# A change to a kernel

A Trainium2 kernel in Tile for eight cores. Each change is traced through the code before it is run; then its result is given, and at the end why.

## The inputs

From the reference program:

~~~python
D_MODEL = 1024
BATCH = 1
SEQ = 256
DEPTH = 1
CHUNK = 64
D_MIX = D_MODEL
D_CONV = D_MIX // 2
CONV_K = 3
D_SSM = D_MIX - D_CONV
SSM_HEADDIM = 64
SSM_HEADS = D_SSM // SSM_HEADDIM
SSM_GROUPS = 2
SSM_STATE = 128
SSM_CONV_K = 4
D_XBC = D_SSM + 2 * SSM_GROUPS * SSM_STATE
D_IN_PROJ = 3 * D_CONV + D_SSM + D_XBC + SSM_HEADS
N_EXPERTS = 64
TOP_K = 8
N_EXPERT_GROUPS = 8
TOPK_GROUPS = 4
D_EXPERT = 256
D_SHARED = 256
ROUTED_SCALE = 2.5
EPS = 1e-6
kernel_name = "hybrid_conv_ssd_moe_adaln_block"
_drawn_inputs = setup_float32
def setup_float32(seed: int = 0) -> dict:
    key = jax.random.key(0)
    ks = iter(jax.random.split(key, 32))
    L = DEPTH
    def nrm(shape, scale):
        return jax.random.normal(next(ks), shape, jnp.float32) * scale
    x = nrm((BATCH, SEQ, D_MODEL), 1.0)
    c = nrm((BATCH, D_MODEL), 1.0)
    w_ada = nrm((L, D_MODEL, 6 * D_MODEL), 0.5 * D_MODEL ** -0.5)
    b_ada = nrm((L, 6 * D_MODEL), 0.02)
    norm_mix_g = 1.0 + nrm((L, D_MODEL), 0.02)
    w_in = nrm((L, D_MODEL, D_IN_PROJ), D_MODEL ** -0.5)
    conv_a_w = nrm((L, CONV_K, D_CONV), CONV_K ** -0.5)
    ssm_conv_w = nrm((L, SSM_CONV_K, D_XBC), SSM_CONV_K ** -0.5)
    ssm_conv_b = nrm((L, D_XBC), 0.02)
    dt0 = jnp.exp(jax.random.uniform(next(ks), (L, SSM_HEADS), jnp.float32, math.log(1e-3), math.log(1e-1)))
    ssm_dt_bias = dt0 + jnp.log(-jnp.expm1(-dt0))
    ssm_a_log = jnp.log(jax.random.uniform(next(ks), (L, SSM_HEADS), jnp.float32, 1.0, 16.0))
    ssm_d = 1.0 + nrm((L, SSM_HEADS), 0.1)
    ssm_norm_g = 1.0 + nrm((L, D_SSM), 0.02)
    w_out = nrm((L, D_MIX, D_MODEL), D_MIX ** -0.5)
    norm_ffn_g = 1.0 + nrm((L, D_MODEL), 0.02)
    w_router = nrm((L, D_MODEL, N_EXPERTS), D_MODEL ** -0.5)
    router_bias = nrm((L, N_EXPERTS), 0.01)
    we_gate = nrm((L, N_EXPERTS, D_MODEL, D_EXPERT), D_MODEL ** -0.5)
    we_up = nrm((L, N_EXPERTS, D_MODEL, D_EXPERT), D_MODEL ** -0.5)
    we_down = nrm((L, N_EXPERTS, D_EXPERT, D_MODEL), D_EXPERT ** -0.5)
    ws_gate = nrm((L, D_MODEL, D_SHARED), D_MODEL ** -0.5)
    ws_up = nrm((L, D_MODEL, D_SHARED), D_MODEL ** -0.5)
    ws_down = nrm((L, D_SHARED, D_MODEL), D_SHARED ** -0.5)
    norm_final_g = 1.0 + nrm((D_MODEL,), 0.02)
    return {"x": x, "c": c, "w_ada": w_ada, "b_ada": b_ada, "norm_mix_g": norm_mix_g,
            "w_in": w_in, "conv_a_w": conv_a_w, "ssm_conv_w": ssm_conv_w, "ssm_conv_b": ssm_conv_b,
            "ssm_dt_bias": ssm_dt_bias, "ssm_a_log": ssm_a_log, "ssm_d": ssm_d, "ssm_norm_g": ssm_norm_g,
            "w_out": w_out, "norm_ffn_g": norm_ffn_g, "w_router": w_router, "router_bias": router_bias,
            "we_gate": we_gate, "we_up": we_up, "we_down": we_down,
            "ws_gate": ws_gate, "ws_up": ws_up, "ws_down": ws_down, "norm_final_g": norm_final_g}
def setup_float32(seed=0):
    import zlib
    import numpy as np
    out = dict(_drawn_inputs(seed))
    spreads = {}
    factors = {}
    for name, (base, spread) in spreads.items():
        noise = np.random.default_rng([zlib.crc32(name.encode()), seed]).standard_normal(out[name].shape)
        drawn = base * np.exp(spread * noise) if base else spread * noise
        out[name] = __import__('jax').numpy.asarray(drawn.astype(out[name].dtype))
    for name, factor in factors.items():
        out[name] = (out[name] * factor).astype(out[name].dtype)
    return out
def setup_inputs():
    return {k: jnp.asarray(v).astype(jnp.bfloat16) for k, v in setup_float32(0).items()}
~~~

## The kernel

This version passes the check below.

~~~python
from concourse import mybir
import concourse.bass as bass
F32 = mybir.dt.float32
BF = mybir.dt.bfloat16
I32 = mybir.dt.int32
ALU = mybir.AluOpType
ACTF = mybir.ActivationFunctionType
RG = [list(range(8))]
ALL = ("core_a", "core_b", "hbm")
EPS = 1e-6
def input_shard_spec():
    return {
        "w_out": (None, None, ALL),
        "norm_ffn_g": (None, ALL),
        "norm_final_g": (ALL,),
        "ssm_norm_g": (None, ALL),
        "conv_a_w": (None, None, ALL),
        "ssm_dt_bias": (None, ALL),
        "ssm_a_log": (None, ALL),
        "ssm_d": (None, ALL),
        "we_gate": (None, ALL, None, None),
        "we_up": (None, ALL, None, None),
        "we_down": (None, ALL, None, None),
        "ws_gate": (None, None, ALL),
        "ws_up": (None, None, ALL),
        "ws_down": (None, ALL, None),
    }
def kernel(tc, ins, outs):
    nc = tc.nc
    with (
        tc.sbuf_pool(name="cst", bufs=1) as cst,
        tc.sbuf_pool(name="wrk", bufs=2) as wrk,
        tc.psum_pool(name="ps", bufs=1) as psp,
    ):
        _body(tc, nc, ins, outs, cst, wrk, psp)
def _body(tc, nc, ins, outs, cst, wrk, psp):
    V, A, G, T, S = nc.vector, nc.scalar, nc.gpsimd, nc.tensor, nc.sync
    def sb(shape, dt, name, tag=None):
        return cst.tile(shape, dt, name=name, tag=tag or name)
    banks = [[0, 1, 4, 5, 6], 0]
    def ps(shape, dt=F32, bank=None):
        if bank is None:
            bank = banks[0][banks[1] % len(banks[0])]
            banks[1] += 1
        return psp.tile(shape, dt, name=f"ps{bank}", tag=f"ps{bank}")
    mA_all = sb([128, 8, 2], F32, "mA_all")
    mB_all = sb([128, 8, 4], F32, "mB_all")
    y_all = sb([128, 8, 256], BF, "y_all")
    ss1_all = sb([8, 256], F32, "ss1_all")
    ss2_all = sb([8, 256], F32, "ss2_all")
    uT = sb([128, 8, 256], BF, "u_all")
    lg_all = [sb([128, 8, 64], F32, f"lg_all{b}") for b in range(2)]
    rs_all = [sb([128, 8, 128], BF, f"rs_all{b}") for b in range(2)]
    x2_all = [sb([128, 8, 65], F32, f"x2_all{b}") for b in range(2)]
    def after(later, earlier, sync=True, why="order"):
        cls = mybir.DependencyClass.Sync if sync else mybir.DependencyClass.NoSync
        tc.add_manual_dep(later.ins, earlier.ins.name, mybir.DependencyInfo(cls, mybir.DependencyReason.DATA), reason=why)
        return later
    pid = nc.partition_id()
    grp = pid // 4
    c_sb = sb([128, 8], BF, "c_sb")
    A.dma_start(out=c_sb[:], in_=ins["c"][0, :].rearrange("(p k) -> p k", k=8))
    wada_v = ins["w_ada"][0, :, :].rearrange("(p k) n -> p k n", k=8)
    W = sb([128, 8, 3, 2048], BF, "W")
    wadaA = W[:, 7, 0, :].rearrange("p (k n) -> p k n", n=256)
    S.dma_start(out=wadaA, in_=wada_v[:, :, bass.ds(pid * 256, 256)])
    x_sb = sb([128, 2, 1024], BF, "x_sb", "t4a")
    x_v = ins["x"][0, :, :].rearrange("(b p) d -> p b d", p=128)
    for b in range(2):
        S.dma_start(out=x_sb[:, b, :], in_=x_v[:, b, :])
    cw = W[0:4, 0, 0, 0:1024]
    S.dma_start(out=cw, in_=ins["ssm_conv_w"][0, :, :])
    cbr = W[0:1, 0, 1, 0:1024]
    S.dma_start(out=cbr, in_=ins["ssm_conv_b"][:, :])
    badaA = sb([1, 256], BF, "badaA")
    A.dma_start(out=badaA[:], in_=ins["b_ada"][:, bass.ds(pid * 256, 256)])
    gmix = sb([8, 128], BF, "gmix")
    A.dma_start(out=gmix[:], in_=ins["norm_mix_g"][0, :].rearrange("(k p) -> k p", p=128))
    misc = sb([1, 256], BF, "misc")
    cwa = sb([3, 64], BF, "cwa")
    win = sb([128, 8, 577], BF, "win")
    win_v = ins["w_in"][0, :, :].rearrange("(k p) n -> p k n", p=128)
    S.dma_start(out=win[:, :, 576:577], in_=win_v[:, :, bass.ds(pid + 3072, 1)])
    small = [
        (misc[:, 0:1], ins["ssm_dt_bias"][:, :]),
        (misc[:, 1:2], ins["ssm_a_log"][:, :]),
        (cwa[:], ins["conv_a_w"][0, :, :]),
        (misc[:, 2:3], ins["ssm_d"][:, :]),
        (misc[:, 64:128], ins["ssm_norm_g"][:, :]),
        (misc[:, 128:256], ins["norm_ffn_g"][:, :]),
    ]
    wadaB = [W[:, 7, 1 + i, :].rearrange("p (k n) -> p k n", n=256) for i in range(2)]
    badaB = sb([1, 512], BF, "badaB")
    xs_sl = sb([128, 2, 128], BF, "xs_sl")
    wout = sb([128, 8, 128], BF, "wout")
    wo_v = ins["w_out"][0, :, :].rearrange("(h k p) n -> h p k n", h=2, p=64)
    wr = sb([128, 8, 64], BF, "wr")
    rb = sb([128, 64], BF, "rb")
    gfb = sb([128, 128], BF, "gfb")
    wsg = sb([128, 8, 64], BF, "wsg")
    wsd = sb([32, 1024], BF, "wsd")
    def load_w_in(gate):
        for i, (dst, src, n) in enumerate((
            (256, grp * 128 + 2560, 128),
            (384, grp * 128 + 2816, 128),
            (0, pid * 64 + 512, 64),
            (64, pid * 64 + 2048, 64),
            (128, pid * 64 + 1024, 64),
            (192, pid * 64 + 1536, 64),
            (512, pid * 64, 64),
        )):
            if i == 2:
                for dst_, src_ in small[0:3]:
                    S.dma_start(out=dst_, in_=src_)
            d_ = S.dma_start(out=win[:, :, dst : dst + n], in_=win_v[:, :, bass.ds(src, n)])
            after(d_, gate, True, "exchange first")
    def load_rest():
        for dst_, src_ in small[3:6]:
            S.dma_start(out=dst_, in_=src_)
        for i in range(2):
            S.dma_start(out=wadaB[i], in_=wada_v[:, :, bass.ds(pid * 512 + 2048 + 256 * i, 256)])
        S.dma_start(out=badaB[:], in_=ins["b_ada"][:, bass.ds(pid * 512 + 2048, 512)])
        S.dma_start(out=xs_sl[:], in_=x_v[:, :, bass.ds(pid * 128, 128)])
        S.dma_start(out=wout[0:64, :, :], in_=wo_v[0])
        S.dma_start(out=wout[64:128, :, :], in_=wo_v[1])
        S.dma_start(out=wr[:], in_=ins["w_router"][0, :, :].rearrange("(k p) n -> p k n", p=128))
        S.dma_start(out=rb[:], in_=ins["router_bias"][0:1, :].to_broadcast([128, 64]))
        S.dma_start(out=wsg[:, :, 0:32], in_=ins["ws_gate"][0, :, :].rearrange("(k p) n -> p k n", p=128))
        S.dma_start(out=wsg[:, :, 32:64], in_=ins["ws_up"][0, :, :].rearrange("(k p) n -> p k n", p=128))
    def load_late(gate):
        after(S.dma_start(out=gfb[:], in_=ins["norm_final_g"][:].unsqueeze(0).to_broadcast([128, 128])), gate, True, "exchange first")
        after(S.dma_start(out=wsd[:], in_=ins["ws_down"][0, :, :]), gate, True, "exchange first")
    def load_weights(lo, hi, gate=None):
        for i in range(lo, hi):
            e, j = divmod(i, 3)
            src = ins[("we_gate", "we_up", "we_down")[j]][0, e, :, :].rearrange("(k p) n -> p k n", p=128)
            d_ = S.dma_start(out=W[:, e, j, :].rearrange("p (k n) -> p k n", n=(256, 256, 1024)[j]), in_=src)
            if gate is not None:
                after(d_, gate, True, "exchange first")
    ones = sb([128, 256], BF, "ones")
    V.memset(ones[:], 1.0)
    o512 = sb([8, 128], F32, "o512")
    V.memset(o512[:], 1.0 / 2048)
    o1024 = sb([8, 128], F32, "o1024")
    V.memset(o1024[:], 1.0 / 1024)
    ident = sb([128, 128], BF, "ident")
    G.affine_select(out=ident[:], in_=ones[:, 0:128], pattern=[[1, 128]], compare_op=ALU.is_equal, fill=0.0, base=0, channel_multiplier=-1)
    identf = sb([128, 128], F32, "identf")
    onef = sb([1, 1], F32, "onef")
    V.memset(onef[:], 1.0)
    posm = sb([128, 128], F32, "posm")
    V.memset(posm[:], 0.0)
    G.affine_select(out=posm[:], in_=posm[:], pattern=[[1, 128]], compare_op=ALU.is_ge, fill=1e30, base=0, channel_multiplier=-1)
    tri = sb([128, 256], BF, "tri")
    V.memset(tri[:], 1.0)
    G.affine_select(out=tri[:, 0:128], in_=tri[:, 0:128], pattern=[[1, 128]], compare_op=ALU.is_ge, fill=0.0, base=0, channel_multiplier=-1)
    iot = sb([128, 256], I32, "iot")
    G.iota(iot[:], pattern=[[1, 256]], base=1, channel_multiplier=0)
    iota1 = sb([128, 256], BF, "iota1")
    zero = sb([128, 128], BF, "zero")
    G.memset(zero[:], 0.0)
    epst = sb([128, 1], F32, "epst")
    V.memset(epst[:], EPS)
    LNEXP = "natural_log_exp_and_others"
    A.preload_act_table_set(LNEXP)
    def rsqrt_eps(out, in_, scale=1.0):
        n = in_.shape[0]
        A.activation(out, in_, ACTF.Ln, bias=epst[0:n, :], scale=scale)
        return A.activation(out, out, ACTF.Exp, scale=-0.5)
    def rsqrt_newton(v):
        sh = list(v.shape)
        yi = sb(sh, I32, "nw_i")
        V.tensor_scalar(yi[:], v[:].bitcast(I32), 1, None, ALU.logical_shift_right)
        V.tensor_scalar(yi[:], yi[:], -1, 0x5F3759DF, ALU.mult, ALU.add)
        y = yi[:].bitcast(F32)
        t = sb(sh, F32, "nw_t")
        o = sb(sh, F32, "nw_o")
        for i in range(3):
            V.tensor_tensor(t[:], y, y, ALU.mult)
            V.tensor_tensor(t[:], t[:], v[:], ALU.mult)
            V.tensor_scalar(t[:], t[:], -0.5, 1.5, ALU.mult, ALU.add)
            V.tensor_tensor(o[:], y, t[:], ALU.mult)
            y = o[:]
        return o
    def preload(name, *prev):
        p = A.preload_act_table_set(name)
        for i in prev:
            after(p, i, False, "table order")
    with tc.collective(
        replica_groups=RG,
        shared_outs=[mA_all[:], mB_all[:], y_all[:], ss1_all[:], ss2_all[:], uT[:], lg_all[0][:], lg_all[1][:], rs_all[0][:], rs_all[1][:], x2_all[0][:], x2_all[1][:]],
        sems=11,
    ) as cc:
        s_mA, s_mB, s_y, s_ss2, s_h, s_lg, s_rs0, s_rs1, s_x20, s_x21, s_lg1 = cc.sems
        def warm(n, prev=None, bank=7):
            w_ = ps([128, 256], F32, bank)
            for i in range(n):
                m = T.matmul(w_[:], ones[:, 0:128], ones[:], start=True, stop=True)
                if i == 0 and prev is not None:
                    after(m, prev, False)
            return m
        def modulation(n, w, bias, out, sem, prev=None, bank=None, cprev=None):
            mps = ps([128, 8], F32, bank)
            for j in range(n):
                for k in range(8):
                    mm = T.matmul(mps[:, j : j + 1], w[j // 2][:, k, 128 * (j % 2) : 128 * (j % 2) + 128], c_sb[:, k : k + 1], start=(k == 0), stop=False)
                    if j == 0 and k == 0 and prev is not None:
                        after(mm, prev, False)
                mm = T.matmul(mps[:, j : j + 1], bias[:, 128 * j : 128 * j + 128], ones[0:1, 0:1], start=False, stop=True)
            m = sb([128, n], F32, f"mod{n}")
            m_op = V.tensor_copy(m[:], mps[:, 0:n])
            if cprev is not None:
                after(m_op, cprev, False)
            cc.remote_dma_broadcast_einops(out[:], m[:], remote_sem=sem, repeat="R p f -> S p R f")
            return mm, m_op
        warm(8)
        mA_mm, mA_op = modulation(2, [wadaA], badaA, mA_all, s_mA)
        load_w_in(mA_mm)
        load_rest()
        wdt = W[:, 0, 2, 0:1024].rearrange("p (k m) -> p k m", m=128)
        cws = sb([4, 384], BF, "cws")
        cbh = sb([1, 384], BF, "cbh")
        G.memset(cws[:], 0.0)
        G.memset(cbh[:], 0.0)
        for dst, src, n in ((64, pid * 64, 64), (128, grp * 128 + 512, 128), (256, grp * 128 + 768, 128)):
            G.tensor_copy(cws[:, dst : dst + n], cw[:, bass.ds(src, n)])
        wdt_op = G.tensor_copy(wdt, win[:, :, 576:577].to_broadcast([128, 8, 128]))
        for dst, src, n in ((64, pid * 64, 64), (128, grp * 128 + 512, 128), (256, grp * 128 + 768, 128)):
            cb_op = after(G.tensor_scalar(cbh[:, dst : dst + n], cbr[:, bass.ds(src, n)], 0.5, None, ALU.mult), wdt_op, False)
        load_weights(0, 1)
        vgm = ps([128, 8])
        w_mm = warm(15, mA_mm)
        vgm_mm = after(T.matmul(vgm[:], gmix[:], ident[0:8, 0:8], start=True, stop=True), w_mm, False)
        warm(2, vgm_mm)
        gm = sb([128, 8], F32, "gm")
        V.tensor_copy(gm[:], vgm[:])
        xn = sb([128, 2, 1024], BF, "xn", "t4b")
        xss = sb([128, 2], F32, "xss")
        A.activation(xn[:, 0, :], x_sb[:, 0, :], ACTF.Square, accum_out=xss[:, 0:1])
        V.tensor_tensor_reduce(xn[:, 1, :], x_sb[:, 1, :], x_sb[:, 1, :], 1.0, 0.0, ALU.mult, ALU.add, xss[:, 1:2])
        rstd = sb([128, 2], F32, "rstd")
        rs_op = rsqrt_eps(rstd[:], xss[:], 1.0 / 1024)
        for b in range(2):
            V.tensor_scalar(xn[:, b, :], x_sb[:, b, :], rstd[:, b : b + 1], None, ALU.mult)
        cc.wait_inc(s_mA, 16, acquire=[mA_all[:]])
        mA = mA_all[:].rearrange("p r j -> p (r j)")
        a1 = sb([128, 8], F32, "a1")
        V.scalar_tensor_tensor(a1[:], mA[:, 8:16], 1.0, gm[:], ALU.add, ALU.mult)
        h1 = sb([128, 8, 256], BF, "h1", "t4c")
        h1_ops = []
        pdt = ps([128, 256], F32, 2)
        def dt_part(k, prev):
            return after(T.matmul(pdt[:], wdt[:, k, :], h1[:, k, :], start=(k == 0), stop=(k == 7)), prev, False)
        for k in range(8):
            tp = ps([128, 256], BF)
            for b in range(2):
                tr_mm = T.transpose(tp[:, 128 * b : 128 * b + 128], xn[:, b, 128 * k : 128 * k + 128], ident[:])
            if k not in (1, 3, 6):
                h1_ops.append(V.tensor_scalar(h1[:, k, :], tp[:], a1[:, k : k + 1], mA[:, k : k + 1], ALU.mult, ALU.add))
            else:
                h1a_op = A.activation(h1[:, k, :], tp[:], ACTF.Identity, bias=mA[:, k : k + 1], scale=a1[:, k : k + 1])
        mm = tr_mm
        for k in range(8):
            mm = dt_part(k, mm)
        dt_mm = mm
        vps = ps([128, 32], F32, 7)
        for j in range(3):
            T.matmul(vps[:, 26 + j : 27 + j], cbh[:, 128 * j : 128 * j + 128], ones[0:1, 0:1], start=True, stop=True)
            mm = T.matmul(vps[:, 8 + 4 * j : 12 + 4 * j], cws[:, 128 * j : 128 * j + 128], ident[0:4, 0:4], start=True, stop=True)
            if j == 0:
                after(mm, dt_mm, False)
        after(T.matmul(vps[0:64, 0:3], cwa[:], ident[0:3, 0:3], start=True, stop=True), mm, False)
        mm = T.matmul(vps[:, 20:22], ones[0:1, 0:128], misc[:, 0:2], start=True, stop=True)
        vec = sb([128, 32], F32, "vec")
        vec_op = A.copy(vec[:, 8:22], vps[:, 8:22])
        A.copy(vec[:, 26:29], vps[:, 26:29])
        A.copy(vec[0:64, 9:12], vps[0:64, 0:3])
        after(vec_op, h1a_op, False)
        nexpA = sb([128, 2], F32, "nexpA")
        A.activation(nexpA[:, 0:1], vec[:, 21:22], ACTF.Exp)
        A.activation(nexpA[:, 1:2], nexpA[:, 0:1], ACTF.Copy, scale=-1.0)
        half = sb([128, 1], F32, "half")
        G.memset(half[:], 0.5)
        G.memset(half[0:64, :], 1.0)
        diag = sb([128, 3, 5, 128], BF, "diag")
        def mkdiag(eng, j, i):
            if i == 4:
                return eng.tensor_scalar(diag[:, j, 4, :], ident[:], vec[:, 26 + j : 27 + j], None, ALU.mult)
            return eng.tensor_scalar(diag[:, j, i, :], ident[:], vec[:, 8 + 4 * j + i : 9 + 4 * j + i], half[:] if j == 0 else 0.5, ALU.mult, ALU.mult)
        for j in (1, 2):
            for i in range(5):
                dg_op = mkdiag(V if j == 1 else G, j, i)
        def proj(lhs, bank, prev=None):
            p = ps([128, 256], F32, bank)
            m = lhs(0).shape[-1]
            for k in range(8):
                mm = T.matmul(p[0:m, :], lhs(k), h1[:, k, :], start=(k == 0), stop=(k == 7))
                if k == 0 and prev is not None:
                    after(mm, prev, False)
            return p, mm
        pB, mm = proj(lambda k: win[:, k, 256:384], 3, mm)
        pC, mm = proj(lambda k: win[:, k, 384:512], 4, mm)
        p1, mm = proj(lambda k: win[:, k, 0:128], 5, mm)
        p2, p2_mm = proj(lambda k: win[:, k, 128:256], 6, mm)
        cin = []
        for j in range(3):
            t_ = sb([128, 260], BF, f"cin{j}")
            G.memset(t_[:, 0:4], 0.0)
            cin.append(t_)
        dtr = sb([128, 256], F32, "dtr")
        dta = sb([128, 256], F32, "dta")
        A.activation(dta[:], pdt[:], ACTF.Abs, bias=vec[:, 20:21])
        A.activation(dta[:], dta[:], ACTF.Exp, scale=-1.0)
        ln_op = A.activation(dta[:], dta[:], ACTF.Ln, bias=1.0)
        dtr_op = V.tensor_scalar(dtr[:], pdt[:], vec[:, 20:21], 0.0, ALU.add, ALU.max)
        preload("exp_and_others", ln_op)
        cin1_op = after(V.tensor_copy(cin[1][:, 4:260], pB[:]), dtr_op, False)
        d_op = cin1_op
        dt_b = sb([128, 256], F32, "dt_b")
        after(V.tensor_tensor(dt_b[:], dtr[:], dta[:], ALU.add), d_op, False)
        csb = sb([128, 256], F32, "csb")
        scan_op = V.tensor_tensor_scan(csb[:], ones[:], dt_b[:], 0.0, ALU.mult, ALU.add)
        cneg = sb([128, 2, 128], F32, "cneg")
        cneg_op = G.tensor_tensor(cneg[:], csb[:].rearrange("p (b l) -> p b l", b=2), posm[:].unsqueeze(1).to_broadcast([128, 2, 128]), ALU.add)
        for i in range(5):
            cneg_op = after(mkdiag(G, 0, i), cneg_op, False)
        dcol = sb([128, 4], F32, "dcol")
        djk = sb([128, 128], F32, "djk")
        d_op = scan_op
        for i, (t_, b) in enumerate(((csb, 0), (csb, 1))):
            d_op = after(V.tensor_tensor_reduce(djk[:], t_[:, 128 * b : 128 * b + 128], ident[:], 1.0, 0.0, ALU.mult, ALU.add, dcol[:, 2 + i : 3 + i]), d_op, False)
        after(G.tensor_copy(identf[:], ident[:]), cneg_op, False)
        after(G.tensor_copy(iota1[:], iot[:]), cneg_op, False)
        dc_op = V.tensor_scalar(dcol[:, 2:4], dcol[:, 2:4], nexpA[:, 0:1], None, ALU.mult)
        A.copy(cin[2][:, 4:260], pC[:])
        A.copy(cin[0][64:128, 4:260], p1[64:128, :])
        cc_t = sb([64, 256], F32, "cc_t")
        A.copy(cc_t[:], p1[0:64, :])
        ca_op = V.tensor_tensor(cin[0][0:64, 4:260], cc_t[:], p2[0:64, :], ALU.mult)
        after(ca_op, dc_op, False)
        for i, (t_, b) in enumerate(((dt_b, 0), (dt_b, 1))):
            after(V.tensor_tensor_reduce(djk[:], t_[:, 128 * b : 128 * b + 128], ident[:], 1.0, 0.0, ALU.mult, ALU.add, dcol[:, i : 1 + i]), ca_op, False)
        e0 = sb([128, 256], F32, "dseg0")
        e1 = sb([128, 128], F32, "dseg1")
        A.activation(e0[:, 128:256], csb[:, 128:256], ACTF.Exp, bias=dcol[:, 2:3], scale=nexpA[:, 1:2])
        A.activation(e0[:, 0:128], cneg[:, 0, :], ACTF.Exp, bias=dcol[:, 2:3], scale=nexpA[:, 1:2])
        A.activation(e1[:], cneg[:, 1, :], ACTF.Exp, bias=dcol[:, 3:4], scale=nexpA[:, 1:2])
        cps = {}
        prev = p2_mm
        for j in (1, 2, 0):
            p = ps([128, 256], F32, (2, 0, 1)[j])
            for i in range(4):
                mm = T.matmul(p[:], diag[:, j, i, :], cin[j][:, 1 + i : 257 + i], start=(i == 0), stop=False)
                if i == 0:
                    after(mm, prev, False)
            prev = T.matmul(p[:], diag[:, j, 4, :], ones[:], start=False, stop=True)
            cps[j] = p
        vps2 = ps([128, 32], F32, 5)
        after(T.matmul(vps2[:, 22:23], misc[:, 128:256], ones[0:1, 0:1], start=True, stop=True), prev, False)
        T.matmul(vps2[64:128, 24:25], ones[0:1, 0:64], misc[:, 2:3], start=True, stop=True)
        prev = T.matmul(vps2[64:128, 25:26], misc[:, 64:128], ones[0:1, 0:1], start=True, stop=True)
        th = [sb([128, 256], F32, f"th{j}") for j in range(4)]
        act_c = [sb([128, 256], BF, f"actc{j}") for j in range(3)]
        tanhs = []
        def silu(j):
            lo = 64 if j == 0 else 0
            tanhs.append(A.activation(th[j][lo:128, :], cps[j][lo:128, :], ACTF.Tanh))
            return V.scalar_tensor_tensor(act_c[j][lo:128, :], th[j][lo:128, :], 1.0, cps[j][lo:128, :], ALU.add, ALU.mult)
        silu(1)
        silu(2)
        A.copy(vec[:, 22:23], vps2[:, 22:23])
        A.copy(vec[64:128, 24:25], vps2[64:128, 24:25])
        A.activation(vec[64:128, 25:26], vps2[64:128, 25:26], ACTF.Copy, scale=0.5)
        dsk, ng, gffn = vec[64:128, 24:25], vec[64:128, 25:26], vec[:, 22:23]
        tanhs.append(A.activation(th[3][64:128, :], p2[64:128, :], ACTF.Tanh, scale=0.5))
        sz = sb([128, 256], F32, "sz")
        szn = sb([128, 256], F32, "szn")
        sz_op = V.scalar_tensor_tensor(sz[64:128, :], th[3][64:128, :], 1.0, p2[64:128, :], ALU.add, ALU.mult)
        xs_op = after(silu(0), sz_op, False)
        A.activation(szn[64:128, :], sz[64:128, :], ACTF.Copy, scale=ng)
        xs, Bt, Ct = act_c
        p3 = ps([128, 256], F32, 3)
        def p3_part(ks, prev):
            for k in ks:
                prev = after(T.matmul(p3[0:64, :], win[:, k, 512:576], h1[:, k, :], start=(k == 0), stop=(k == 7)), prev, False)
            return prev
        p3_mm = p3_part(range(3), prev)
        g0 = ps([128, 256], F32, 4)
        after(T.matmul(g0[:], Bt[:, 0:128], Ct[:], start=True, stop=True), p3_mm, False)
        g1p = ps([128, 128], F32, 5)
        p3_mm = g1_mm = T.matmul(g1p[:], Bt[:, 128:256], Ct[:, 128:256], start=True, stop=True)
        p3_mm = p3_part(range(3, 4), g1_mm)
        m0 = sb([128, 256], BF, "m0")
        m1 = sb([128, 128], BF, "m1")
        m0_op = V.tensor_tensor(m0[:], g0[:], e0[:], ALU.mult)
        m1_op = after(V.tensor_tensor(m1[:], g1p[:], e1[:], ALU.mult), m0_op, False)
        dtx = sb([128, 2, 64], BF, "dtx")
        for b in range(2):
            tp = ps([128, 64], BF, (6, 0)[b])
            tp_mm = after(T.transpose(tp[:], xs[64:128, 128 * b : 128 * b + 128], ident[64:128, 64:128]), p3_mm, False)
            V.tensor_scalar(dtx[:, b, :], tp[:], dcol[:, b : b + 1], None, ALU.mult)
        p3_mm = p3_part(range(4, 8), tp_mm)
        cb_t = sb([64, 256], F32, "cb_t")
        preload(LNEXP, *tanhs, A.copy(cb_t[:], p3[0:64, :]))
        yp = ps([128, 256], F32, 1)
        after(T.matmul(yp[64:128, :], dtx[:, 0, :], m0[:], start=True, stop=False), p3_mm, False)
        yp_mm = T.matmul(yp[64:128, 128:256], dtx[:, 1, :], m1[:], start=False, stop=True)
        y_sb = sb([128, 256], BF, "y_sb")
        yv = sb([128, 256], F32, "yv")
        yv_op = V.scalar_tensor_tensor(yv[64:128, :], xs[64:128, :], dsk, yp[64:128, :], ALU.mult, ALU.add)
        ya_op = after(V.tensor_tensor(y_sb[0:64, :], cps[0][0:64, :], cb_t[:], ALU.mult), yv_op, False)
        y_op = V.tensor_tensor(y_sb[64:128, :], yv[64:128, :], szn[64:128, :], ALU.mult)
        after(y_op, ya_op, False)
        cc.remote_dma_broadcast_einops(y_all[:], y_sb[:], remote_sem=s_y, repeat="R p f -> S p R f")
        yvz_op = V.tensor_tensor(yv[64:128, :], yv[64:128, :], sz[64:128, :], ALU.mult)
        ysq = sb([128, 256], BF, "ysq")
        A.activation(ysq[64:128, :], yv[64:128, :], ACTF.Square)
        mB_mm, mB_op = modulation(4, wadaB, badaB, mB_all, s_mB, warm(4, yp_mm), 4, yvz_op)
        ssp = ps([1, 256], F32, 5)
        mB_mm = warm(2, mB_mm)
        ss_mm = after(T.matmul(ssp[:], ones[64:128, 0:1], ysq[64:128, :], start=True, stop=True), mB_mm, False)
        ss1 = sb([1, 256], F32, "ss1")
        ss1_cp = V.tensor_copy(ss1[:], ssp[:])
        cc.remote_dma_broadcast_einops(ss1_all[:], ss1[:], remote_sem=s_y, repeat="R p f -> S (R p) f")
        load_weights(1, 4, ss1_cp)
        xsT = sb([128, 256], F32, "xsT")
        tp = ps([128, 256], BF, 6)
        for b in range(2):
            t_ = T.transpose(tp[:, 128 * b : 128 * b + 128], xs_sl[:, b, :], ident[:])
            after(t_, ss_mm, False)
        w_mm = warm(11, t_)
        after(V.tensor_copy(xsT[:], tp[:]), ss1_cp, False)
        cc.wait_inc(s_mB, 16, acquire=[mB_all[:]])
        mB = mB_all[:].rearrange("p r j -> p (r j)")
        own = sb([128, 4], F32, "own")
        after(V.tensor_copy(own[:], mB.rearrange("p (s c) -> p s c", c=8)[:, 0:4, bass.ds(pid, 1)].squeeze(2)), ss1_cp, False)
        a2 = sb([128, 1], F32, "a2")
        V.scalar_tensor_tensor(a2[:], own[:, 2:3], 1.0, gffn, ALU.add, ALU.mult)
        wra = sb([128, 64], F32, "wra")
        V.tensor_scalar(wra[:], wr[:, bass.ds(pid, 1), :].squeeze(1), a2[:], None, ALU.mult)
        shh = sb([128, 2, 8], BF, "shh")
        after(V.tensor_copy(shh[:, 0, :], mB[:, 8:16]), y_op, False)
        V.tensor_tensor(shh[:, 1, :], mB[:, 8:16], shh[:, 0, :], ALU.subtract)
        dg2 = sb([128, 128], BF, "dg2")
        dsh = sb([128, 2, 8, 128], BF, "dsh", "t4a")[:, 0, :, :]
        for k in range(8):
            G.tensor_scalar(dsh[:, k, :], ident[:], mB[:, 8 + k : 9 + k], None, ALU.mult)
        G.tensor_scalar(dg2[:], ident[:], own[:, 3:4], None, ALU.mult)
        cc.wait_inc(s_y, 32, acquire=[y_all[:], ss1_all[:]])
        rp = ps([128, 256], F32, 1)
        after(T.matmul(rp[:], o512[:], ss1_all[:], start=True, stop=True), w_mm, False)
        rsb = sb([128, 256], F32, "rsb", "dtr")
        rsqrt_eps(rsb[:], rp[:])
        pa = ps([128, 256], F32, 2)
        pb = ps([128, 256], F32, 3)
        for r in range(8):
            T.matmul(pa[:], wout[0:64, r, :], y_all[0:64, r, :], start=(r == 0), stop=(r == 7))
            pb_mm = T.matmul(pb[:], wout[64:128, r, :], y_all[64:128, r, :], start=(r == 0), stop=(r == 7))
        slp = ps([128, 64], F32, 0)
        for i in range(2):
            for k in range(8):
                sl_mm = T.matmul(slp[:], shh[:, i, k : k + 1].to_broadcast([128, 128]), wr[:, k, :], start=(i == 0 and k == 0), stop=(i == 1 and k == 7))
                if i == 0 and k == 0:
                    after(sl_mm, pb_mm, False)
        shc_p = ps([64, 1], F32, 4)
        for i in range(2):
            for k in range(8):
                sl_mm = after(T.matmul(shc_p[:], wsg[:, k, :], shh[:, i, k : k + 1], start=(i == 0 and k == 0), stop=(i == 1 and k == 7)), sl_mm, False)
        shc = sb([64, 1], F32, "shc")
        x1 = sb([128, 256], F32, "x1")
        x1b = sb([128, 256], F32, "x1b", "th2")
        V.scalar_tensor_tensor(x1b[:], pb[:], own[:, 0:1], rsb[:], ALU.mult, ALU.mult)
        V.scalar_tensor_tensor(xsT[:], pa[:], own[:, 0:1], xsT[:], ALU.mult, ALU.add)
        x1_op = V.tensor_tensor(x1[:], x1b[:], xsT[:], ALU.add)
        x1q = sb([128, 256], BF, "x1q")
        A.activation(x1q[:], x1[:], ACTF.Square)
        ssp2 = ps([1, 256], F32, 5)
        ss2_mm = T.matmul(ssp2[:], ones[:, 0:1], x1q[:], start=True, stop=True)
        ss2 = sb([1, 256], F32, "ss2")
        V.tensor_copy(ss2[:], ssp2[:])
        cc.remote_dma_broadcast_einops(ss2_all[:], ss2[:], remote_sem=s_ss2, repeat="R p f -> S (R p) f")
        lgp = ps([128, 2, 64], F32, 6)
        for b in range(2):
            lg_mm = T.matmul(lgp[:, b, :], x1[:, 128 * b : 128 * b + 128], wra[:], start=True, stop=True)
            after(lg_mm, ss2_mm, False)
        for b in range(2):
            lgs = sb([128, 64], F32, f"lgs{b}")
            lgs_op = V.tensor_copy(lgs[:], lgp[:, b, :])
            cc.remote_dma_broadcast_einops(lg_all[b][:], lgs[:], remote_sem=(s_lg, s_lg1)[b], repeat="R p f -> S p R f")
        slog = sb([128, 64], F32, "slog")
        after(V.tensor_copy(slog[:], slp[:]), x1_op, False)
        after(V.tensor_copy(shc[:], shc_p[:]), x1_op, False)
        warm(5, lg_mm)
        u = sb([128, 256], BF, "u")
        u_op = A.activation(u[:], x1[:], ACTF.Copy, scale=a2[:])
        cc.remote_dma_broadcast_einops(uT[:], u[:], remote_sem=s_h, repeat="R p f -> S p R f")
        load_late(lgs_op)
        load_weights(4, 24, lgs_op)
        cc.wait_inc(s_ss2, 16, acquire=[ss2_all[:]])
        rp2 = ps([128, 258], F32, 4)
        for b in range(2):
            T.matmul(rp2[:, 256 + b : 257 + b], ss2_all[:, 128 * b : 128 * b + 128], o1024[:, 0:1], start=True, stop=True)
        rp2_mm = T.matmul(rp2[:, 0:256], o1024[:], ss2_all[:], start=True, stop=True)
        rsb2 = sb([128, 258], F32, "rsb2")
        ln2 = sb([128, 256], F32, "ln2", "csb")
        irb = sb([128, 256], BF, "irb")
        rt2 = rsb2[:, 256:258]
        warm(8, rp2_mm)
        lg = sb([128, 2, 64], F32, "lg")
        sc = sb([128, 2, 64], F32, "sc")
        last = {}
        def order(key, op):
            if key in last:
                after(op, last[key], False)
            last[key] = op
            return op
        act = lambda *a_, **k_: order("act", A.activation(*a_, **k_))
        act(rt2, rp2[:, 256:258], ACTF.Ln, bias=epst[:])
        act(rt2, rt2, ACTF.Exp, scale=-0.5)
        act(ln2[:], rp2[:, 0:256], ACTF.Ln, bias=epst[:])
        for b in range(2):
            cc.wait_inc((s_lg, s_lg1)[b], 16, acquire=[lg_all[b][:]])
            order("dve", V.tensor_reduce(lg[:, b, :], lg_all[b][:].rearrange("p r f -> p f r"), mybir.AxisListType.X, ALU.add))
            order("dve", V.scalar_tensor_tensor(sc[:, b, :], lg[:, b, :], rt2[:, b : b + 1], slog[:], ALU.mult, ALU.add))
            order("dve", V.tensor_scalar(sc[:, b, :], sc[:, b, :], -80.0, None, ALU.max))
            act(sc[:, b, :], sc[:, b, :], ACTF.Exp, scale=-1.0)
            if b == 0:
                act(irb[:], ln2[:, 0:256], ACTF.Exp, scale=0.5)
            act(sc[:, b, :], sc[:, b, :], ACTF.Ln, bias=1.0)
            act(sc[:, b, :], sc[:, b, :], ACTF.Exp, scale=-1.0)
            if b == 0:
                act(rsb2[:, 0:256], ln2[:], ACTF.Exp, scale=-0.5)
        preload("silu_and_others", last["act"])
        cc.wait_inc(s_h, 16, acquire=[uT[:]])
        h2t = sb([128, 2, 1024], BF, "h2t", "t4b")
        for b in range(2):
            for h in range(2):
                tp = ps([128, 512], F32, 2 * b + h)
                for k in range(4 * h, 4 * h + 4):
                    o_ = tp[:, 128 * (k % 4) : 128 * (k % 4) + 128]
                    T.matmul(o_, irb[:, 128 * b : 128 * b + 128], dsh[:, k, :], start=True, stop=False)
                    T.matmul(o_, uT[:, k, 128 * b : 128 * b + 128], ident[:], start=False, stop=True)
                A.activation(h2t[:, b, 512 * h : 512 * h + 512], tp[:], ACTF.Copy, scale=rt2[:, b : b + 1])
        shp = ps([64, 256], F32, 0)
        for k in range(8):
            T.matmul(shp[:], wsg[:, k, :], uT[:, k, :], start=(k == 0), stop=(k == 7))
        shs = sb([64, 256], F32, "shs")
        shid = sb([32, 256], BF, "shid")
        xp = ps([128, 4, 128], F32, 5)
        xp0 = ps([128, 4, 128], F32, 7)
        for h in range(2):
            after(T.matmul(xp0[:, 2 * h : 2 * h + 2, :], zero[:], ones[:], start=True, stop=True), rp2_mm, False)
            after(T.matmul(xp[:, 2 * h : 2 * h + 2, :], zero[:], ones[:], start=True, stop=True), rp2_mm, False)
        banks[0] = [6, 7]
        sel = sb([128, 2, 64], F32, "sel")
        top = sb([128, 16, 8], F32, "top")
        gsc = sb([128, 16], F32, "gsc")
        gtop = sb([128, 2, 8], F32, "gtop")
        pen = sb([128, 16], F32, "pen")
        selm = sb([128, 2, 64], F32, "selm")
        gt = sb([128, 2, 64], F32, "gt")
        etop = sb([128, 2, 8], F32, "etop")
        wsum = sb([128, 2], F32, "wsum")
        mk = sb([128, 2, 8], BF, "mk")
        def best_of_groups(b):
            yield V.tensor_tensor(sel[:, b, :], sc[:, b, :], rb[:], ALU.add)
            for g in range(8):
                yield V.max(top[:, 8 * b + g, :], sel[:, b, 8 * g : 8 * g + 8])
        def choose(b):
            gs_ = slice(8 * b, 8 * b + 8)
            yield V.tensor_tensor(gsc[:, gs_], top[:, gs_, 0], top[:, gs_, 1], ALU.add)
            yield V.max(gtop[:, b, :], gsc[:, gs_])
            yield V.tensor_scalar(pen[:, gs_], gsc[:, gs_], gtop[:, b, 3:4], -1e30, ALU.is_lt, ALU.mult)
            yield V.tensor_tensor(
                selm[:, b, :].rearrange("p (g e) -> p g e", e=8),
                sel[:, b, :].rearrange("p (g e) -> p g e", e=8),
                pen[:, gs_].unsqueeze(2).to_broadcast([128, 8, 8]),
                ALU.add,
            )
            yield V.max(etop[:, b, :], selm[:, b, :])
            yield V.tensor_scalar(mk[:, b, :], selm[:, b, bass.ds(pid * 8, 8)], etop[:, b, 7:8], None, ALU.is_ge)
        for op in best_of_groups(0):
            order("dve", op)
        first = choose(0)
        for n_, op in enumerate(best_of_groups(1)):
            order("dve", op)
            if n_ in (0, 2, 4, 6, 7, 8):
                order("dve", next(first))
        for op in first:
            order("dve", op)
        for op in choose(1):
            mk_op = order("dve", op)
        rkp = ps([128, 4, 8], F32, 1)
        T.matmul(rkp[:, 2, :], tri[:, 128:256], mk[:, 0, :], start=True, stop=False)
        T.matmul(rkp[:, 2, :], tri[:, 128:256], mk[:, 1, :], start=False, stop=True)
        T.matmul(rkp[:, 0, :], tri[:, 0:128], mk[:, 0, :], start=True, stop=True)
        T.matmul(rkp[:, 1, :], tri[:, 128:256], mk[:, 0, :], start=True, stop=False)
        rk_mm = T.matmul(rkp[:, 1, :], tri[:, 0:128], mk[:, 1, :], start=False, stop=True)
        warm(7, rk_mm, 2)
        cnt = sb([1, 10], I32, "cnt")
        V.tensor_scalar(cnt[:, 0:8], rkp[0:1, 2, :], 1.0, 128.0, ALU.max, ALU.min)
        rkm = sb([128, 2, 8], F32, "rkm")
        rkm_op = V.tensor_tensor(rkm[:], rkp[:, 0:2, :], mk[:], ALU.mult)
        gu = ps([128, 4, 128], F32, 4)
        for h in range(2):
            T.matmul(gu[:, 2 * h : 2 * h + 2, :], zero[:], ones[:], start=True, stop=True)
        gown = sb([128, 2, 8], BF, "gown")
        def make(e, base, sr):
            dyn = lambda ap: ap.shape_from_register(sr) if sr is not None else ap
            if isinstance(e, int):
                wslice = lambda j, o, n: W[:, e, j, o : o + n]
                col = lambda t, b: t[:, b, e : e + 1]
            else:
                wslice = lambda j, o, n: W[:, bass.ds(e, 1), j, o : o + n].squeeze(1)
                col = lambda t, b: t[:, b, bass.ds(e, 1)]
            P = wrk.tile([128, 2, 128], BF, name="P")
            xg = wrk.tile([128, 8, 128], BF, name="xg")
            PT = wrk.tile([128, 256], BF, name="PT", bufs=3)
            h_ = wrk.tile([128, 2, 128], BF, name="hid")
            def build():
                for b in range(2):
                    op = V.tensor_scalar(P[:, b, :], iota1[:, base : base + 128], col(rkm, b), None, ALU.is_equal)
                return op
            def gather(h):
                xp_ = xp0 if h == 1 and isinstance(e, int) and e == 0 else xp
                for k in range(4):
                    kk = 4 * h + k
                    for b in range(2):
                        T.matmul(dyn(xp_[:, k, :]), h2t[:, b, 128 * kk : 128 * kk + 128], dyn(P[:, b, :]), start=(b == 0), stop=(b == 1))
                if h == 0:
                    return V.tensor_copy(xg[:, 0:4, :], xp_[:])
                return A.copy(xg[:, 4:8, :], xp_[:])
            def ptmat(prev=None):
                pt = ps([128, 260])
                for b in range(2):
                    T.matmul(pt[:, 256:257], P[:, b, :], col(gown, b), start=(b == 0), stop=(b == 1))
                for b in range(2):
                    T.matmul(pt[:, 128 * b : 128 * b + 128], P[:, b, :], ident[:], start=True, stop=True)
                gs = wrk.tile([128, 1], F32, name="gs")
                gs_op = V.tensor_copy(gs[:], pt[:, 256:257])
                if prev is not None:
                    after(gs_op, prev, False)
                V.tensor_scalar(PT[:], pt[:, 0:256], gs[:], None, ALU.mult)
            def gateup():
                for j in range(2):
                    for f in range(2):
                        for k in range(8):
                            T.matmul(dyn(gu[:, 2 * j + f, :]), wslice(j, 256 * k + 128 * f, 128), dyn(xg[:, k, :]), start=(k == 0), stop=(k == 7))
                s_ = wrk.tile([128, 2, 128], BF, name="sg")
                A.activation(s_[:], gu[:, 0:2, :], ACTF.Silu)
                return V.tensor_tensor(h_[:], s_[:], gu[:, 2:4, :], ALU.mult)
            y = wrk.tile([128, 1024], BF, name="y")
            def down():
                for h in range(2):
                    yp_ = ps([128, 512])
                    for k in range(2):
                        T.matmul(yp_[:], h_[:, k, :], wslice(2, 1024 * k + 512 * h, 512), start=(k == 0), stop=(k == 1))
                    if h == 0:
                        V.tensor_copy(y[:, 0:512], yp_[:])
                    else:
                        A.copy(y[:, 512:1024], yp_[:])
            def scatter(t0, t1, last, first=False):
                for d in range(8):
                    T.matmul(acc[d // 2][:, d % 2, t0:t1], y[:, 128 * d : 128 * d + 128], PT[:, t0:t1], start=(first and d % 2 == 0), stop=last, skip_group_check=True)
            return build, gather, ptmat, gateup, down, scatter
        def finish_routing(xg_op):
            for b in range(2):
                after(
                    V.scalar_tensor_tensor(gt[:, b, :], selm[:, b, :], etop[:, b, 7:8], sc[:, b, :], ALU.is_ge, ALU.mult, accum_out=wsum[:, b : b + 1]),
                    xg_op, False,
                )
            V.reciprocal(wsum[:], wsum[:])
            for b in range(2):
                g_op = V.tensor_scalar(gown[:, b, :], gt[:, b, bass.ds(pid * 8, 8)], wsum[:, b : b + 1], 2.5, ALU.mult, ALU.mult)
            return g_op
        def shared_hidden(prev):
            shg = sb([64, 256], F32, "shg", "cc_t")[0:32, :]
            A.activation(shg, shs[0:32, :], ACTF.Silu, bias=shc[0:32, :])
            shu = sb([64, 256], F32, "shu", "cb_t")[0:32, :]
            after(V.tensor_scalar(shu, shs[32:64, :], shc[32:64, :], None, ALU.add), prev, False)
            V.tensor_tensor(shid[:], shu, shg, ALU.mult)
        acc = []
        st = []
        for i in range(10):
            if i < 8:
                n = T.value_load(cnt[0:1, i : i + 1], min_val=1, max_val=128)
                sr = T.shape_register(i)
                T.move_shape([sr], [[(1, n)]])
                st.append(make(i, 0, sr))
                p_op = st[i][0]()
                xg_op = st[i][1](0)
                if i == 0:
                    after(V.tensor_tensor(shs[:], shp[:], rsb2[0:64, 0:256], ALU.mult), p_op, False)
                    st[i][1](1)
                    cmx = sb([1, 1], F32, "cmx")
                    cx_op = V.tensor_reduce(cmx[:], rkp[0:1, 2, :], mybir.AxisListType.X, ALU.max)
                    V.tensor_copy(cnt[:, 8:9], cmx[:])
                    after(cx_op, p_op, False)
                    finish_routing(xg_op)
                    warm(5, None, 2)
            if 2 <= i:
                st[i - 2][4]()
            if 1 <= i < 9:
                hid_op = st[i - 1][3]()
            if i == 1:
                st[0][2](hid_op)
                warm(3, None, 2)
            if i == 2:
                shared_hidden(hid_op)
            if i < 8:
                if i > 0:
                    st[i][1](1)
                    st[i][2]()
            if i == 1:
                warm(3, None, 3)
                acc.extend(ps([128, 2, 256], F32, i_) for i_ in range(4))
            if i == 4:
                for d in range(8):
                    T.matmul(acc[d // 2][:, d % 2, :], wsd[:, 128 * d : 128 * d + 128], shid[:], start=False, stop=False, skip_group_check=True)
            if i == 8:
                mx = nc.values_load(cnt[0:1, 8:9], min_val=0, max_val=256)
            if i == 9:
                with tc.If(mx > 128):
                    with tc.For_i(0, 8, 1) as e:
                        build, gather, ptmat, gateup, down, scatter = make(e, 128, None)
                        build(), gather(0), gather(1), ptmat(), gateup(), down(), scatter(0, 256, False)
            if 2 <= i < 9:
                st[i - 2][5](0, 256, False, i == 2)
        po = sb([128, 2, 8, 128], BF, "po", "t4a")
        for b in range(2):
            tb = slice(128 * b, 128 * b + 128)
            st[7][5](128 * b, 128 * b + 128, True)
            for i in range(4):
                o_, i_ = po[:, b, 2 * i : 2 * i + 2, :], acc[i][:, :, tb]
                if i % 2 == 0:
                    V.tensor_copy(o_, i_)
                else:
                    A.copy(o_, i_)
            cc.remote_dma_broadcast_einops(rs_all[b][:], po[:, b, :, :], remote_sem=(s_rs0, s_rs1)[b], rearrange="R p S f -> S p R f")
        x2p = [ps([128, 128], F32, 6 + b) for b in range(2)]
        for b in range(2):
            T.matmul(x2p[b][:], x1[:, 128 * b : 128 * b + 128], identf[:], start=True, stop=False)
        warm_ps = ps([128, 512], F32, 4)
        for _ in range(5):
            T.matmul(warm_ps[:, 0:256], ones[:, 0:128], ones[:], start=True, stop=True)
        x2k = [sb([128, 65], F32, f"x2k{b}") for b in range(2)]
        for b in range(2):
            cc.wait_inc((s_rs0, s_rs1)[b], 16, acquire=[rs_all[b][:]])
            for r in range(8):
                T.matmul(x2p[b][:], rs_all[b][:, r, :], dg2[:], start=False, stop=(r == 7))
            jk = wrk.tile([128, 128], F32, name="jk", tag="junk")
            jk_op = A.activation(jk[:], x2p[b][:], ACTF.Square, accum_out=x2k[b][:, 0:1])
            V.tensor_tensor(x2k[b][:, 1:65].bitcast(BF), x2p[b][:], gfb[:], ALU.mult)
            cc.remote_dma_broadcast_einops(x2_all[b][:], x2k[b][:], remote_sem=(s_x20, s_x21)[b], repeat="R p f -> S p R f")
        preload(LNEXP, jk_op)
        o_sb = sb([128, 2, 8, 128], BF, "o_sb", "t4c")
        def inv_rms(b):
            cc.wait_inc((s_x20, s_x21)[b], 16, acquire=[x2_all[b][:]])
            r3 = sb([128, 1], F32, f"r3{b}")
            op = V.tensor_reduce(r3[:], x2_all[b][:, :, 0:1].rearrange("p r f -> p f r"), mybir.AxisListType.X, ALU.add)
            rsqrt_eps(r3[:], r3[:], 1.0 / 1024)
            return r3, op
        def scaled(b, r3, k, prev):
            xv = x2_all[b][:, :, 1:65].bitcast(BF)
            op = V.tensor_scalar(o_sb[:, b, 0:k, :], xv[:, 0:k, :], r3[:], None, ALU.mult)
            if prev is not None:
                after(op, prev, False)
            A.activation(o_sb[:, b, k:8, :], xv[:, k:8, :], ACTF.Identity, scale=r3[:])
            S.dma_start(out=outs[0][0, 128 * b : 128 * b + 128, :], in_=o_sb[:, b, :, :].rearrange("p r f -> p (r f)"))
        r30, _ = inv_rms(0)
        r31, r31_op = inv_rms(1)
        scaled(0, r30, 6, r31_op)
        scaled(1, r31, 5, None)
~~~

## The check

Each version is built for the chip and then run in the instruction-level simulator with its race detector on. The run must end, and the outputs must be finite and agree with the reference within bounds. A version can fail by a data race, a semaphore race, a deadlock, NaN or inf, wrong values, a read of memory that it has not written, or a refusal by the build. The simulator fills memory that was never written with NaN and refuses most reads of bytes that still belong to an earlier tile. Tile gives a tile its slot at its first write; tiles of one tag take their slots in the order in which the code first writes them, while other ready work may be reordered; a deadlock over slots is found when the kernel is built.

## Change 1, to the kernel above

~~~diff
--- before.py
+++ after.py
@@ -744,12 +744,13 @@
         for _ in range(5):
             T.matmul(warm_ps[:, 0:256], ones[:, 0:128], ones[:], start=True, stop=True)
         x2k = [sb([128, 65], F32, f"x2k{b}") for b in range(2)]
+        sqt = [sb([128, 1], F32, f"sqt{b}") for b in range(2)]
         for b in range(2):
             cc.wait_inc((s_rs0, s_rs1)[b], 16, acquire=[rs_all[b][:]])
             for r in range(8):
                 T.matmul(x2p[b][:], rs_all[b][:, r, :], dg2[:], start=False, stop=(r == 7))
             jk = wrk.tile([128, 128], F32, name="jk", tag="junk")
-            jk_op = A.activation(jk[:], x2p[b][:], ACTF.Square, accum_out=x2k[b][:, 0:1])
+            jk_op = A.activation(jk[:], x2p[b][:], ACTF.Square, accum_out=sqt[b][:, 0:1])
             V.tensor_tensor(x2k[b][:, 1:65].bitcast(BF), x2p[b][:], gfb[:], ALU.mult)
             cc.remote_dma_broadcast_einops(x2_all[b][:], x2k[b][:], remote_sem=(s_x20, s_x21)[b], repeat="R p f -> S p R f")
         preload(LNEXP, jk_op)
~~~

### Trace

1. The diff has two edits.
   - Hunk line 1 adds `sqt = [sb([128, 1], F32, f"sqt{b}") for b in range(2)]`. These are two SBUF tiles from pool `cst`, tags `sqt0` and `sqt1`, 4 bytes per partition each before padding.
   - Hunk line 2 moves the accumulator output of the Square activation from `x2k[b][:, 0:1]` to `sqt[b][:, 0:1]`. No PSUM bank, semaphore or loop bound changes.

2. Operand legality of the new destination. `sqt[b][:, 0:1]` is a [128, 1] F32 SBUF operand on ScalarE. The same form appears in `accum_out=xss[:, 0:1]`, a [128, 1] F32 column in SBUF. ScalarE writes SBUF and has an accumulator output, so engine and memory agree. Two tiny tiles add at most a few hundred padded bytes per partition. Legality closes here.

3. Who writes `x2k[b]` after the edit? The tile is `sb([128, 65], F32, f"x2k{b}")`, that is 65 words per partition.
   - Word 0 was written by the Square's `accum_out`. That write now goes to `sqt[b]`.
   - Words 1 to 64 are written by `V.tensor_tensor(x2k[b][:, 1:65].bitcast(BF), x2p[b][:], gfb[:], ALU.mult)`, which is 64 words seen as 128 bf16 elements, matching the 128 columns of `x2p[b]`.
   - No other line writes `x2k`. Tags `x2k0` and `x2k1` are used once each, with `bufs=1`, so no earlier tile of the same tag leaves bytes there on purpose.
   Word 0 therefore has no writer in either trip.

4. Who reads word 0? `cc.remote_dma_broadcast_einops(x2_all[b][:], x2k[b][:], remote_sem=(s_x20, s_x21)[b], repeat="R p f -> S p R f")` takes the whole tile, all 65 words.
   - Trip b=0: the source is `x2k0`, words 0 to 64 on 128 partitions. Word 0 is unwritten.
   - Trip b=1: the same with `x2k1`.
   The destination `x2_all[b]` is [128, 8, 65], so each of the 8 ranks deposits an unwritten word 0 in its slot.

5. Does the unwritten word matter downstream? `inv_rms(b)` waits `cc.wait_inc((s_x20, s_x21)[b], 16, acquire=[x2_all[b][:]])`, then runs `V.tensor_reduce(r3[:], x2_all[b][:, :, 0:1].rearrange("p r f -> p f r"), ..., ALU.add)`. This sums exactly the eight words 0. Then `rsqrt_eps(r3[:], r3[:], 1.0 / 1024)` makes the scale, and `scaled` multiplies every element of `o_sb` by it. Nothing replaces the sum, and `sqt` is read by no line at all.

6. What does the first reader meet: NaN, or a refusal? The check says memory never written is NaN and that bytes still belonging to an earlier tile are refused. Could `x2k0` lie on released bytes? `cst` is a `bufs=1` pool open for the whole kernel and each tag has its own slot, so `x2k0` has bytes nobody else used: never written, hence NaN fill. The tile does get its slot, because the VectorE product is its first write. The source of the broadcast is then an owned tile with one column of fill.

7. Which label covers that read? The stated refusal concerns bytes that belong to an earlier tile. Fill in an owned tile is carried as NaN. The broadcast is a byte copy, so it need not notice; the first arithmetic use is `V.tensor_reduce` in `inv_rms`, whose sum is NaN, and `Ln`, `Exp` and the output follow. On the other side, a check for unwritten reads on the copy itself would report one step sooner. The printed lines do not show one, and the check's text speaks of a fill for never-written memory. That leans to NaN over a read report.

8. Ordering of the new and old accesses. The broadcast formerly waited for both the ScalarE accumulate and the VectorE product. It now waits for the product, which writes words 1 to 64. Could that be a race? `sqt[b]` has a single writer and no reader, and the product still precedes the broadcast through `x2k[b]`. Both Square and product read `x2p[b]` in one PSUM bank; that pair is unchanged, and a bank conflict between engines is serialized by Tile.

9. Semaphores. `s_x20` and `s_x21` still receive one broadcast per rank and `wait_inc(..., 16)` is unchanged, as is the byte count. `preload(LNEXP, jk_op)` still follows the second Square. Nothing can hang.

10. Forecast. The fault is certain on every schedule: column 0 of both `x2k` tiles is sent without a writer, and the row sum of squares for all 256 tokens becomes fill from eight ranks. NaN surfaces in `r3` and covers the whole output. The nearest rival is a report of an uninitialized read at the broadcast. Build, race and deadlock outcomes have no support in the steps.

Verdict before the run: it produces NaN or inf (chance of passing: 2 in 100).

### Result

The version read memory that it had not written, or went out of bounds.

~~~text
concourse.bass_interp.WorkerFailure: Worker process crashed during simulation: 1 (exit code 1), 2 (exit code 1), 3 (exit code 1), 5 (exit code 1), 6 (exit code 1), 7 (exit code 1), 8 (exit code 1)
Worker 1 raised RuntimeError: Attempt to read data for sbuf tensor x2k0_1828 (id: 195) accessed memory that's partially uninitialized
(The other workers' errors are in this exception's `raised`, and on stderr.)
~~~

## Trying a fix

Steps 3 and 4 already name the fault: `x2k0_1828` (id 195), reported by Worker 1, is `x2k[0]`, and its word 0 has no writer before the broadcast reads it. A repair has to supply each `sqt[b]` sum there; `x2k[1]` has the same gap.

~~~diff
--- before.py
+++ after.py
@@ -753,4 +753,5 @@
             jk_op = A.activation(jk[:], x2p[b][:], ACTF.Square, accum_out=sqt[b][:, 0:1])
             V.tensor_tensor(x2k[b][:, 1:65].bitcast(BF), x2p[b][:], gfb[:], ALU.mult)
+            V.tensor_copy(x2k[b][:, 0:1], sqt[b][:])
             cc.remote_dma_broadcast_einops(x2_all[b][:], x2k[b][:], remote_sem=(s_x20, s_x21)[b], repeat="R p f -> S p R f")
         preload(LNEXP, jk_op)
~~~

The copy fills word 0 and the product fills words 1 to 64, so all 65 words are written in both trips before the broadcast. Tile makes the copy wait for the Square and the broadcast wait for the copy. Source and destination are both F32, so the sum is unchanged. No tile, bank or semaphore count is added. One more VectorE instruction could shift the schedule, but no cyclic wait arises. Chance of passing: 96 in 100.

The patched version passed the check.

The run confirms that filling word 0 from `sqt[b]` cures the fault and keeps the separate accumulator tile; the patched version was not run on a chip. The broadcast waits for the Square, as before the change, and now also for the copy between them. No order beyond what the data needs is added. Restoring `accum_out=x2k[b][:, 0:1]` would mend it too, but would take back the change.

## Why change 1 failed

The deciding rule comes from the check, which fails a version that reads memory it has not written, and from the message, whose "partially uninitialized" shows that one unwritten column in a tile is enough. Before the change, the Square's `accum_out` supplied that word.

A chip would be harmed too: `inv_rms` sums word 0 from all eight ranks and scales every output row by the result, so leftover bytes would replace the sums of squares. No chip run is shown.

The trace in hindsight. The forecast was not right in the outcome: it expected NaN in the output, and the run stopped at a refused read. The cause was found in steps 3 and 4, and the patched version bears it out.

Step 7 is false where it says "The broadcast is a byte copy, so it need not notice". The message reports a read of `x2k0` itself, ahead of the reduction over `x2_all`. The step's preference for NaN was a guess about the checker, although the check as given lists a read of unwritten memory as a failure.

Step 10 repeats it: "NaN surfaces in `r3` and covers the whole output". The reported failure comes before any such value is shown.

To carry over. When a write, such as an accumulator output, is redirected to a new tile, check whether any read of the old tile still covers the bytes that it filled, and count the written words against the words read. An unwritten column that is sent by a broadcast with `repeat=`, as here, is refused at that read in this simulator, before any arithmetic on it.
